# A change to a kernel

A Trainium2 kernel in raw Bass for eight cores. Each change is traced through the code before it is run; then its result is given, and at the end why.

## The inputs

From the reference program:

~~~python
D_MODEL = 1024
BATCH = 4
SEQ = 4096
DEPTH = 2
FOURIER_GROUPS = 4
FOURIER_GROUP_DIM = D_MODEL // 8
FOURIER_WIDTH = FOURIER_GROUPS * FOURIER_GROUP_DIM
DIFF_HEADS = 4
DIFF_QK_DIM = D_MODEL // 16
DIFF_V_DIM = 2 * DIFF_QK_DIM
DIFF_WIDTH = DIFF_HEADS * DIFF_V_DIM
DIFF_QK_WIDTH = DIFF_HEADS * 2 * DIFF_QK_DIM
EVEN_IN_WIDTH = FOURIER_WIDTH + 2 * DIFF_QK_WIDTH + DIFF_WIDTH
EVEN_MIX_WIDTH = FOURIER_WIDTH + DIFF_WIDTH
Q_BLOCK = 128
REL_BUCKETS = 32
REL_MAX_DIST = 128
SGU_CHUNK = 128
SGU_GROUPS = 8
SGU_WIDTH = D_MODEL
SGU_GROUP_DIM = SGU_WIDTH // SGU_GROUPS
D_FF = ((-(-8 * D_MODEL // 3) + 255) // 256) * 256
RMS_EPS = 1e-6
N_EVEN = (DEPTH + 1) // 2
N_ODD = DEPTH // 2
kernel_name = 'hybrid_fourier_diffattn_sgu_encoder'
def setup_inputs(seed: int = 0) -> dict:
    key = jax.random.key(seed)
    ks = jax.random.split(key, 20)
    f32 = jnp.float32
    nrm = lambda k, shape, scale: jax.random.normal(k, shape, f32) * scale
    gain = lambda k, shape: 1.0 + 0.02 * jax.random.normal(k, shape, f32)
    return {
        'x': jax.random.normal(ks[0], (BATCH, SEQ, D_MODEL), f32),
        'rel_bias_table': nrm(ks[1], (REL_BUCKETS, DIFF_HEADS), 0.5),
        'norm_mix_g': gain(ks[2], (DEPTH, D_MODEL)),
        'norm_ffn_g': gain(ks[3], (DEPTH, D_MODEL)),
        'even_w_in': nrm(ks[4], (N_EVEN, D_MODEL, EVEN_IN_WIDTH), D_MODEL ** -0.5),
        'even_w_out': nrm(ks[5], (N_EVEN, EVEN_MIX_WIDTH, D_MODEL), EVEN_MIX_WIDTH ** -0.5),
        'diff_lambda': nrm(ks[6], (N_EVEN, 4, DIFF_QK_DIM), 0.1),
        'diff_subln_g': gain(ks[7], (N_EVEN, DIFF_V_DIM)),
        'odd_w_uv': nrm(ks[8], (N_ODD, D_MODEL, 2 * SGU_WIDTH), D_MODEL ** -0.5),
        'odd_v_norm_g': gain(ks[9], (N_ODD, SGU_WIDTH)),
        'odd_w_s': nrm(ks[10], (N_ODD, SGU_GROUPS, SGU_CHUNK, SGU_CHUNK), SGU_CHUNK ** -0.5),
        'odd_b_s': gain(ks[11], (N_ODD, SGU_GROUPS, SGU_CHUNK)),
        'odd_w_out': nrm(ks[12], (N_ODD, SGU_WIDTH, D_MODEL), SGU_WIDTH ** -0.5),
        'ffn_w1': nrm(ks[13], (DEPTH, D_MODEL, D_FF), D_MODEL ** -0.5),
        'ffn_w3': nrm(ks[14], (DEPTH, D_MODEL, D_FF), D_MODEL ** -0.5),
        'ffn_w2': nrm(ks[15], (DEPTH, D_FF, D_MODEL), D_FF ** -0.5),
        'final_norm_g': gain(ks[16], (D_MODEL,)),
    }
~~~

## The kernel

This version passes the check below. Parts that the changes do not touch are left out, as marked.

~~~python
import math
import numpy as np
import ml_dtypes
from contextlib import ExitStack
import concourse.bass as bass
import concourse.mybir as mybir
from concourse.bass_utils import run_bass_kernel_spmd
F32 = mybir.dt.float32
BF16 = mybir.dt.bfloat16
I32 = mybir.dt.int32
AF = mybir.ActivationFunctionType
ALU = mybir.AluOpType
D = 1024
S = 4096
# ... lines 15 to 37 left out
class KB:
    def __init__(self, nc, es):
        self.nc = nc
        self.es = es
        self.eng = dict(pe=nc.tensor, act=nc.scalar, dve=nc.vector, pool=nc.gpsimd, sp=nc.sync)
        self.esem = {k: es.enter_context(nc.semaphore("e_" + k)) for k in self.eng}
# ... lines 44 to 46 left out
        self.load = dict(act=0.0, dve=0.0)
        self.regions = []
    def tile(self, name, lo, size):
        b = Buf(name)
        b.lo, b.hi = lo, lo + size
        b.over = [o for o in self.regions if o.lo < b.hi and b.lo < o.hi]
        self.regions.append(b)
        return b
    def place(self, lo, size, bufs):
        for b in bufs:
            b.lo, b.hi = lo, lo + size
        over = [o for o in self.regions if o.lo < lo + size and lo < o.hi]
        for b in bufs:
            b.over = over
        self.regions.extend(bufs)
        return bufs
    def retire(self, lo, size):
        self.regions = [o for o in self.regions if not (lo <= o.lo and o.hi <= lo + size)]
    def _wait(self, e, evs):
# ... lines 66 to 74 left out
        for key, (sem, val, _) in best.items():
            self.eng[e].wait_ge(sem, val)
# ... lines 77 to 94 left out
    def acquire(self, e, reads=(), writes=()):
# ... lines 96 to 100 left out
    def op(self, e, fn, reads=(), writes=()):
        self._wait(e, self._deps(reads, writes))
        ev = self._signal(e, fn())
        self._commit(ev, reads, writes)
        return ev
    def group(self, e, fns, reads=(), writes=(), acquire=True):
        if acquire:
            self._wait(e, self._deps(reads, writes))
        inst = None
        for fn in fns:
            inst = fn()
        ev = self._signal(e, inst)
        self._commit(ev, reads, writes)
        return ev
    def dma(self, q, out, in_, reads=(), writes=(), sembuf=None, waw=True):
        deps = self._deps(reads, writes)
        if not waw:
            ws = {id(b.w) for b in writes if b.w is not None}
            deps = [e for e in deps if id(e) not in ws]
        self._wait(q, deps)
        sb = sembuf if sembuf is not None else (writes[0] if writes else reads[0])
        if sb.sem is None:
            sb.key = "d%d" % len(self.dbufs)
            sb.sem = self.es.enter_context(self.nc.semaphore("s_" + sb.key))
            self.dbufs.append(sb)
        sb.cnt += 16
        self.eng[q].dma_start(out=out, in_=in_).then_inc(sb.sem, 16)
        ev = (sb.sem, sb.cnt, sb.key)
        self._commit(ev, reads, writes)
        return ev
    def barrier(self):
        evs = [(self.esem[e], self.ecnt[e], e) for e in self.eng if self.ecnt[e] > 0]
# ... lines 133 to 139 left out
def build():
# ... lines 141 to 144 left out
    w_in_d = din("w_in", [D, 2048])
# ... lines 146 to 167 left out
    with es:
        arena = es.enter_context(nc.sbuf_tensor("arena", [128, 207 * 512], BF16))
        psum = es.enter_context(nc.psum_tensor("psum", [128, 4096], F32))
        k = KB(nc, es)
        def view(off_kib, shape, dt):
            esz = 2 if dt == BF16 else 4
            n = 1
            for s_ in shape[1:]:
                n *= s_
            o = int(off_kib * 512)
            a = arena[:, o:o + n * esz // 2]
            if dt == F32:
                a = a.bitcast(F32)
            if len(shape) == 3:
                a = a.rearrange("p (a b) -> p a b", a=shape[1])
            elif len(shape) == 4:
                a = a.rearrange("p (a b c) -> p a b c", a=shape[1], b=shape[2])
            return a
        def bank(i, n=512):
            return psum[:, i * 512:i * 512 + n]
        def bank_bf(i):
            return psum[:, i * 512:(i + 1) * 512].bitcast(BF16)
        bankB = [Buf("bank%d" % i) for i in range(8)]
# ... lines 191 to 195 left out
        def evac(out, in_, reads, writes, scale=None, n=512, eng=None):
            e = eng or k.pick(0.25 + n / 1000.0)
            if e == "act":
                if scale is None:
                    return k.op("act", lambda: nc.scalar.copy(out=out, in_=in_), reads, writes)
                return k.op("act", lambda: nc.scalar.activation(out=out, in_=in_, func=AF.Copy, scale=float(scale)), reads, writes)
            if scale is None:
                return k.op("dve", lambda: nc.vector.tensor_copy(out=out, in_=in_), reads, writes)
            return k.op("dve", lambda: nc.vector.tensor_scalar(out=out, in0=in_, scalar1=float(scale), scalar2=None, op0=ALU.mult), reads, writes)
        ident = view(200, [128, 128], BF16)
        identf = view(200.25, [128, 128], F32)
        junk = view(201, [128, 1024], BF16)
        junkD = view(206, [128, 128], BF16)
        junkAB = Buf("junkA")
        junkDB = Buf("junkD")
# ... lines 211 to 216 stand in the diff
        gsubB = Buf("gsub")
        lamB = Buf("lam")
        bconstB = Buf("bconst")
        ss_ap = small[:, 0:8]
        rt_ap = small[:, 8:16]
        rstd_ap = small[:, 16:24]
# ... lines 223 to 244 left out
        def newton(st, n, inv_d, emit=None):
            SS, X, Y, T, sB = st
            SS, X, Y, T = SS[:, 0:n], X[:, 0:n], Y[:, 0:n], T[:, 0:n]
# ... lines 248 to 273 left out
        def nt_apply(stY, i, tile, gv, gvB, slot, slotB):
            st, Y = stY
            k.op("dve", lambda: nc.vector.scalar_tensor_tensor(out=slot, in0=hres[:, tile, :], scalar=Y[:, i:i + 1], in1=gv, op0=ALU.mult, op1=ALU.mult),
                 reads=list(hB[tile]) + [st[4], gvB], writes=[slotB])
# ... lines 278 to 290 left out
        def warm_pe(n):
            bi = next_bank()
            k.group("pe", [(lambda: nc.tensor.matmul(bank(bi, 256), lhsT=ident, rhs=warm, start=True, stop=True)) for _ in range(n)],
                    reads=[identB, warmB], writes=[bankB[bi]])
# ... lines 295 to 299 left out
        fT = view(133, [128, 4, 2048], BF16)
        aT = view(149, [128, 4, 2048], BF16)
        wzT = view(104.5, [128, 4, 1024], BF16)
# ... lines 303 to 310 left out
        Wzp = view(177, [128, 8, 512], BF16)
# ... lines 312 to 314 left out
        cheb = view(199, [128, 128], BF16)
        jrev = view(199.25, [128, 128], BF16)
        hnTB = k.place(0, 64, [Buf("hnT%d" % i) for i in range(32)])
        KTB = {h: k.place(64 + 8 * h, 8, [Buf("KT") for _ in range(8)]) for h in range(2)}
        QTB = {}
        QTB[0] = QTB[1] = k.place(80, 8, [Buf("QT") for _ in range(8)])
        VB = {0: k.place(88, 16.25, [Buf("V") for _ in range(16)])}
        onesB = [k.tile("ones0", 88, 16.25)]
        wzTB = k.tile("wzT", 104.5, 8)
# ... lines 324 to 328 left out
        WzpB = k.tile("Wzp", 177, 8)
# ... lines 330 to 332 left out
        constB = k.tile("fconst", 199, 0.5)
# ... lines 334 to 344 left out
                k.dma("sp", xt[g % 2][:, t, :], xv[:, tile_of(4 * g + t), :], reads=gate, writes=[xtB[g % 2][t]])
        k.dma("sp", gvec, gvecs_d[0:1, :].partition_broadcast(128), writes=[gvecB])
        load_x(0)
        for nm, dst, c0 in (("k", wk_s, 1024), ("v", wv_s, 1536), ("q", wq_s, 512)):
# ... lines 349 to 357 left out
        def squares(g):
            st = stat_set()
            for t in range(4):
                sumsq(st, t, xt[g % 2][:, t, :], [xtB[g % 2][t]])
            normY[g] = st
        def rstd(g):
            st = normY[g]
            normY[g] = (st, newton(st, 4, 1.0 / D))
        def apply(n):
            g, t = n // 4, n % 4
            st, Y = normY[g]
            k.op("dve", lambda: nc.vector.scalar_tensor_tensor(out=hn[n % 3], in0=xt[g % 2][:, t, :], scalar=Y[:, t:t + 1], in1=gvec, op0=ALU.mult, op1=ALU.mult),
                 reads=[xtB[g % 2][t], st[4], gvecB], writes=[hnB[n % 3]])
        def do_tr(n):
            if n >= 32:
                return
            tl = tile_of(n)
            bi = next_bank()
            bb = bank_bf(bi)
# ... lines 377 to 383 stand in the diff
                if (n + 2) % 4 == 3 and n // 4 + 2 < 8:
                    load_x(n // 4 + 2)
        squares(0)
        rstd(0)
        apply(0)
        apply(1)
# ... lines 390 to 396 stand in the diff
        def load_lam():
# ... lines 398 to 403 stand in the diff
                                                                op0=ALU.mult, op1=ALU.mult, accum_out=lsum[:, 1:2]), reads=[lamB, smallB], writes=[smallB, junkDB])
            k.op("act", lambda: nc.scalar.activation(out=lexp, in_=lsum, func=AF.Exp), reads=[smallB], writes=[smallB])
            k.op("dve", lambda: nc.vector.tensor_tensor(out=ltmp, in0=lexp[:, 1:2], in1=lexp[:, 0:1], op=ALU.subtract), reads=[smallB], writes=[smallB])
            k.op("dve", lambda: nc.vector.tensor_scalar(out=nlam, in0=ltmp, scalar1=-LAM_INIT0, scalar2=None, op0=ALU.add), reads=[smallB], writes=[smallB])
            k.op("dve", lambda: nc.vector.tensor_scalar(out=gsub, in0=gsub, scalar1=1.0 - LAM_INIT0, scalar2=None, op0=ALU.mult), reads=[gsubB], writes=[gsubB])
        def fold_wz(k0, k1):
# ... lines 410 to 422 stand in the diff
        for g in range(8):
            a1, a2 = pairs[g]
            step = a2 - a1
            own4 = hnT.rearrange("p k (f t c) -> p k f t c", f=2, t=16)
# ... lines 427 to 433 left out
            def proj_k(h):
                bi = next_bank()
                bk = bank(bi)
                k.group("pe", [(lambda kk=kk: nc.tensor.matmul(bk, lhsT=wk_s[:, kk, h * 128:(h + 1) * 128], rhs=own4[:, kk, :, a1:a2 + 1:step, :], start=(kk == 0), stop=(kk == 7)))
                               for kk in range(8)], reads=[wB["k"]] + gB, writes=[bankB[bi]])
                kv = KTh[h].rearrange("p (f t c) -> p f t c", f=2, t=16)[:, :, a1:a2 + 1:step, :]
                evac(kv, bk.rearrange("p (f t c) -> p f t c", f=2, t=2), [bankB[bi]], [KTB[h][g]], eng="act")
            def proj_q():
                bi = next_bank()
                bk = bank(bi)
                fns = []
                for h in range(2):
                    fns += [(lambda kk=kk, h=h: nc.tensor.matmul(bk[:, h * 256:(h + 1) * 256], lhsT=wq_s[:, kk, h * 128:(h + 1) * 128], rhs=own4[:, kk, 0, a1:a2 + 1:step, :], start=(kk == 0), stop=(kk == 7)))
                            for kk in range(8)]
                k.group("pe", fns, reads=[wB["q"]] + gB[0:2], writes=[bankB[bi]])
                qv = QT01.rearrange("p h (t c) -> p h t c", t=16)[:, :, a1:a2 + 1:step, :]
                evac(qv, bk.rearrange("p (h t c) -> p h t c", h=2, t=2), [bankB[bi]], [QTB[0][g]], scale=0.125, eng="act")
            def proj_v(f):
                bi = next_bank()
                bk = bank(bi)
                fns = []
                for t in range(2):
                    tl = 16 * f + pairs[g][t]
                    fns += [(lambda kk=kk, t=t, tl=tl: nc.tensor.matmul(bk[:, t * 256:(t + 1) * 256], lhsT=hnT[:, kk, tl * 128:(tl + 1) * 128], rhs=wv_s[:, kk, :], start=(kk == 0), stop=(kk == 7)))
                            for kk in range(8)]
                k.group("pe", fns, reads=[wB["v"]] + gB[2 * f:2 * f + 2], writes=[bankB[bi]])
                vv = Vp[0][:, 16 * f + a1:16 * f + a2 + 1:step, :, 0:128]
                evac(vv, bk.rearrange("p (t h e) -> p t h e", t=2, h=2), [bankB[bi]], [VB[0][2 * g + f]], eng="act")
# ... lines 462 to 480 left out
            def fold2(a):
# ... lines 482 to 484 left out
                bk = bank(bi)
                fns = [lambda: nc.tensor.matmul(bk, lhsT=jrev, rhs=up1, start=True, stop=(a == 0), skip_group_check=True)]
                rd = [constB, identB, up1B]
# ... lines 488 to 501 left out
                        fold2(a)
            n0 = 4 * (g + 1)
            if g > 0:
# ... lines 505 to 515 stand in the diff
                fold_wz(0, 2)
            do_tr(n0 + 2)
            if g == 7:
                fourier_cols(6)
                even_odd(7)
            proj_v(1)
# ... lines 522 to 528 left out
                fourier_cols(7)
            elif g > 0:
                fourier_cols(g - 1)
# ... lines 532 to 543 stand in the diff
                    if it_.get("pre") is not None:
                        it_["pre"]()
# ... lines 546 to 553 stand in the diff
                    k.acquire("pe", reads=it_["rd"], writes=[bankB[it_["b"]]])
# ... lines 555 to 565 stand in the diff
                    fstate["cur"] = None
                    it_["fin"](it_["b"])
                    if one or not flush:
                        return
                else:
                    for f in fns:
                        f()
# ... lines 573 to 579 stand in the diff
        rowt = view(125, [128, 4, 512], BF16)
        fTB = [k.tile("fT", 133, 16) for _ in range(4)]
        tabB = [k.tile("tabc", 153, 8), k.tile("tabs", 189, 8)]
        rowtB = k.tile("rowt", 125, 4)
        osls = (slice(0, 2048, 4), slice(2, 2048, 4), slice(1, 1024, 2), slice(1025, 2048, 2))
        k.dma("sp", rowt[0:1], rowt_d, writes=[rowtB])
# ... lines 586 to 589 left out
        def dft_item(c, fi):
# ... lines 591 to 593 left out
            T_ = ct if fi < 2 else st_
            fns = [(lambda b, a=a: nc.tensor.matmul(bank(b), lhsT=Zf[:, base + a, l0:l0 + 128], rhs=T_[:, a, :], start=(a == 0), stop=False, skip_group_check=True)) for a in range(8)]
            rd = [tabB[0] if fi < 2 else tabB[1], rowtB, rowB] + ZfB[base:base + 8]
# ... lines 597 to 599 left out
            else:
                rl, rr = (rowd, 2) if fi < 2 else (rowb, 3)
                fns.append(lambda b: nc.tensor.matmul(bank(b), lhsT=rl[0:1, l0:l0 + 128], rhs=rowt[0:1, rr, :], start=False, stop=True, skip_group_check=True))
            if fi == 2:
                rd.append(tabB[0])
                fns += [(lambda b, a=a: nc.tensor.matmul(bank(b)[0:4, :], lhsT=Zf[:, base + a, 256:260], rhs=ct[:, a, :], start=False, stop=False, skip_group_check=True)) for a in range(8)]
                rl2, rr2 = (rowb, c) if c < 2 else (rowd, 2)
# ... lines 607 to 613 stand in the diff
            for fi in (0, 1, 2):
                fq.append(dft_item(c, fi))
            if c < 3:
                fq.append(load_item(lambda c=c: load_tab(c + 1, 0)))
# ... lines 618 to 635 stand in the diff
            onesB.append(k.tile("ones1", 116.5, 16.25))
            k.op("dve", lambda: nc.vector.memset(Vp[1][:, :, :, 128:129], 1.0), writes=[onesB[1]])
            for b_ in VB[1]:
                b_.over = [onesB[1]]
        def kq_item(w_, wn, h, dst, dstB, j, scale):
            fns = [(lambda b, kk=kk: nc.tensor.matmul(bank(b), lhsT=w_[:, kk, :], rhs=hnT[:, kk, j * 512:(j + 1) * 512], start=(kk == 0), stop=(kk == 7))) for kk in range(8)]
            it_ = mm_item(fns, hnTB[4 * j:4 * j + 4], None)
            def load():
# ... lines 644 to 647 left out
        def v_item(tp):
            fns = []
            for t in range(2):
                tl = 2 * tp + t
                fns += [(lambda b, kk=kk, t=t, tl=tl: nc.tensor.matmul(bank(b)[:, t * 256:(t + 1) * 256], lhsT=hnT[:, kk, tl * 128:(tl + 1) * 128], rhs=wv23[:, kk, :], start=(kk == 0), stop=(kk == 7)))
                        for kk in range(8)]
            it_ = mm_item(fns, hnTB[2 * tp:2 * tp + 2], None)
            it_["unit"] = 0.5
            def load():
                it_["rd"] = it_["rd"] + [HB["v"]]
            it_["load"] = load
# ... lines 659 to 675 stand in the diff
            KTB[3] = k.place(64, 8, [Buf("KT") for _ in range(8)])
            QTB[3] = k.place(80, 4, [Buf("QT") for _ in range(4)])
        def load_outproj():
# ... lines 679 to 685 stand in the diff
            def comb(fi, half):
# ... lines 687 to 723 stand in the diff
        EB = view(181.25, [128, 1152], F32)
        EBo = view(185.75, [128, 512], F32)
        a_t = view(187.75, [128, 512], BF16)
        Pn = view(197, [128, 1024], BF16)
        PB = [k.tile("P%d" % i, 165 + 2 * i, 2) for i in range(4)]
# ... lines 729 to 731 left out
        EBB = k.tile("EB", 181.25, 4.5)
        EBoB = k.tile("EBo", 185.75, 2)
        a_tB = k.tile("a_t", 187.75, 1)
        ATB = {}
# ... lines 736 to 738 left out
        Lq = [psum[:, 0:1024], psum[:, 1024:2048]]
        iters = [(h_, qc_) for h_ in range(2) for qc_ in range(4)] + [(2, 0), (2, 1), (3, 0), (3, 1), (2, 2), (3, 2), (2, 3), (3, 3)]
        step_of = {it_: 32 * i for i, it_ in enumerate(iters)}
# ... lines 742 to 747 left out
        for qc_ in range(4):
            near_at = {p_: kt_ for kt_, p_ in NEAR_POS[qc_]}
            far = [kt_ for kt_ in range(32) if kt_ not in near_at.values()]
# ... lines 751 to 762 stand in the diff
            sched.setdefault(G, []).append(fn)
        for i_, (h_, qc_) in enumerate(iters):
# ... lines 765 to 778 stand in the diff
            if h < 2:
                return KTB[h][group_of[kt % 16]]
            return KTB[h][kt // 4]
        def qbufs(h, qc):
# ... lines 783 to 789 left out
        def qk(G):
            h, qc = iters[G // 32]
# ... lines 792 to 798 left out
        def softmax_tile(G):
            h, qc = iters[G // 32]
            kt = orders[qc][G % 32]
            pb = G % 4
            i = G % 2
            LBs = [bankB[2 * i], bankB[2 * i + 1]]
            ebB = None
            if kt < 16:
                dl = kt * 128 - qc * 512
                if -255 < dl < 639:
                    eb, ebB = EB[:, 512 - dl:1024 - dl], EBB
                else:
                    col = 3 * h + (1 if dl >= 639 else 0)
# ... lines 812 to 819 stand in the diff
                k.op("act", lambda: nc.scalar.activation(out=Tn.rearrange("p m q -> p (m q)"), in_=Lq[i], func=AF.Exp), reads=LBs, writes=[TnB])
                k.op("dve", lambda: nc.vector.tensor_tensor(out=Pn.rearrange("p (m q) -> p m q", m=2), in0=Tn, in1=eb.unsqueeze(1).to_broadcast([128, 2, 512]), op=ALU.mult),
                     reads=[TnB, ebB], writes=[PnB])
            return ebB is not None
        def av(G, near=False):
            it = G // 32
            h, qc = iters[it]
            pos = G % 32
            kt = orders[qc][pos]
            P_, PB_ = (Pn, PnB) if near else (Pb[G % 4], PB[G % 4])
            rd = [PB_, vbuf(h, kt), onesB[h // 2]]
            def mm(idx):
                c0 = 2048 + (idx // 3) * 512 + (idx % 3) * 129
# ... lines 833 to 851 left out
        def epi_ops(it):
# ... lines 853 to 857 left out
            st = stat_set()
# ... lines 859 to 867 left out
            Y = newton(st, 4, 1.0 / 128, emit=lambda fn: d(fn, [st[4]], [st[4]]))
# ... lines 869 to 872 left out
            def queue_tr():
                fns = [(lambda b, q_=q_: nc.tensor.transpose(out=bank_bf(b)[:, q_ * 128:(q_ + 1) * 128], in_=a_t[:, q_ * 128:(q_ + 1) * 128], identity=ident)) for q_ in range(4)]
                it_ = mm_item(fns, [a_tB, identB], None)
                it_["unit"] = 0.3
                def load():
                    if qc == 0:
                        ATB_r = k.place(149 + 4 * h, 4, [Buf("aT") for _ in range(4)])
                        for q_ in range(4):
                            ATB[(h, q_)] = ATB_r[q_]
                it_["load"] = load
# ... lines 883 to 895 stand in the diff
                op_ = mq.pop(0)
                if op_ is not None:
                    op_()
                n_ -= 1
        hn2 = [view(o_, [128, 1024], BF16) for o_ in (112, 114, 198)]
        gvF = view(100, [128, 1024], F32)
# ... lines 902 to 909 left out
        NX = {}
        w2sem = Buf("w2sem")
        def load_gain(idx):
            k.dma("sp", gvF, gvecs_d[idx:idx + 1, :].partition_broadcast(128), writes=[NX["gvFB"]])
        def load_w13(l, jp, sl):
            cs = slice(jp * 256, (jp + 1) * 256)
            k.dma("pool", w13[sl][:, 0, :, :], w1_d[l][:, cs].rearrange("(k p) c -> p k c", p=128), writes=[NX["w13B"][sl][0]])
# ... lines 917 to 925 stand in the diff
                trd.add(t)
            it_["fin"] = fin
            return it_
        trd = set()
        def ffn0_prep():
            NX["gvFB"] = k.tile("gvF", 100, 4)
            load_gain(1)
            NX["hnTB"] = k.place(84, 16, [Buf("hnT_") for _ in range(8)])
# ... lines 934 to 959 stand in the diff
        for c in range(NC_):
            G = g_now[0] = 2 * c
            near = []
            for g_ in (G, G + 1):
                for fn in sched.pop(g_, ()):
                    fn()
                near.append(softmax_tile(g_))
            if c + 1 < NC_:
                if G + 2 == step_of[(2, 0)]:
                    force_until(lambda: VB[1][15].w is not None and KTB[2][7].w is not None)
                if G + 2 == step_of[(3, 0)]:
                    force_until(lambda: 3 in KTB and KTB[3][7].w is not None)
# ... lines 972 to 979 stand in the diff
            if near[0]:
                pend.append(G)
# ... lines 982 to 1004 stand in the diff
            if bank_rr[0] % 2:
                bank_rr[0] += 1
            i = bank_rr[0] % 8
            bank_rr[0] += 2
            return i
        def ffn(l, up_hook=None, pre_down1=None, down1_hook=None, warm_pairs=1):
# ... lines 1011 to 1013 left out
            hnTB_, hn2B = NX["hnTB"], NX["hn2B"]
            pair_ctr = [0]
            w2_next = [0]
            def load_pair():
# ... lines 1018 to 1021 left out
                for _ in range(2):
                    if i >= 1 and w2_next[0] < NJ:
# ... lines 1024 to 1026 left out
                        k.dma("pool", W2[j], w2_d[l][j * 128:(j + 1) * 128, :], writes=[W2B[j]], sembuf=w2sem)
# ... lines 1028 to 1054 left out
            def down(blk, hook=None):
                for t in range(8):
# ... lines 1057 to 1059 left out
                    for half in range(2):
                        bi = next_bank()
                        hs_ = slice(half * 512, (half + 1) * 512)
                        k.group("pe", [(lambda j=j: nc.tensor.matmul(bank(bi), lhsT=GT[:, j, t * 128:(t + 1) * 128], rhs=W2[j][:, hs_], start=(j == 0), stop=(j == NJ - 1)))
                                       for j in range(NJ)], reads=[GTB[j][t // 4] for j in range(NJ)] + W2B, writes=[bankB[bi]])
                        k.op("dve", lambda: nc.vector.tensor_tensor(out=hres[:, tile, hs_], in0=bank(bi), in1=hres[:, tile, hs_], op=ALU.add),
                             reads=[bankB[bi]], writes=[hB[tile][half]])
            box = {}
            def up_hook0(n_):
# ... lines 1069 to 1074 stand in the diff
                if t >= 1:
                    nt_tr(hn2[(t - 1) % 3], hn2B[(t - 1) % 3], t - 1, hnT_, hnTB_)
            up(0, up_hook0)
            down(0, hook1)
            nt_tr(hn2[7 % 3], hn2B[7 % 3], 7, hnT_, hnTB_)
# ... lines 1080 to 1112 left out
        for cb, off in ((0, 148), (1, 160)):
# ... lines 1114 to 1116 left out
        for kk in range(8):
            k.dma("pool", w_o1[kk], w_out1_d[kk * 128:(kk + 1) * 128, :], writes=[w_o1B[kk]], sembuf=w_o1B[0])
# ... lines 1119 to 1138 left out
        hnTB_, hn2B = NX["hnTB"], NX["hn2B"]
# ... lines 1140 to 1234 left out
                k.dma("sp", out_d[tile * 128:(tile + 1) * 128, :], FN["ot"][i], reads=[FN["otB"][i]], writes=[FN["stB"][i]])
        NX["hn2B"][2] = k.tile("hn2c", 198, 2)
# ... lines 1237 to 1241 left out
    half, max_exact = 16, 8
# ... lines 1243 to 1265 left out
    cheb = np.concatenate([np.cos(ang(np.arange(65))), np.sin(ang(np.arange(1, 64)))], axis=1) / math.sqrt(128.0)
# ... lines 1267 to 1270 left out
    return dict(dft=bf(dft), rowt=bf(rowt), cheb=bf(cheb), jrev=bf(jrev))
# ... lines 1272 to 1323 left out
        per_half.append(dict(wown=wown, woth=woth, bconst=bc, **_CONST_CACHE[hf]))
# ... lines 1325 to 1347 left out
~~~

## The check

Each version is built for the chip and then run in the instruction-level simulator with its race detector on. The run must end, and the outputs must be finite and agree with the reference within bounds. A version can fail by a data race, a semaphore race, a deadlock, NaN or inf, wrong values, a read of memory that it has not written, or a refusal by the build. The simulator fills memory that was never written with NaN and refuses most reads of bytes that still belong to an earlier tile. The race detector takes semaphore waits and drains, with what follows from them, as order. Queue order serves between TensorE's matmuls and transposes, except in the row-tile case below; on another engine it does not order a compute instruction's write after an earlier compute instruction's read, whatever the distance. It also counts as data races, when nothing orders them, two engines on one PSUM bank and 32-partition quadrant, reads included; two matmuls from different row tiles of one tiling mode into one bank and quadrant; and two Pool instructions in which different Q7 cores both read or both write the same 16 partitions, the cores being counted from each operand's start partition. A wait on an engine's compute instruction covers its earlier compute instructions. Most reads of SBUF or PSUM bytes last written under another tensor's name are refused, padding included.

## Change 1, to the kernel above

~~~diff
--- before.py
+++ after.py
@@ -211,6 +211,7 @@
         small = view(203, [128, 256], F32)
         gsub = view(204, [128, 128], F32)
         lam_sb = view(204.5, [128, 256], F32)
+        nbias = small[:, 40:44]
         bconst = view(205.5, [128, 12], F32)
         identB = Buf("ident")
         smallB = Buf("small")
@@ -377,7 +378,7 @@
             k.group("pe", [(lambda kk=kk: nc.tensor.transpose(out=bb[:, kk * 128:(kk + 1) * 128], in_=hn[n % 3][:, kk * 128:(kk + 1) * 128], identity=ident))
                            for kk in range(8)], reads=[hnB[n % 3], identB], writes=[bankB[bi]])
             evac(hnT[:, :, tl * 128:(tl + 1) * 128], bb.rearrange("p (a b) -> p a b", a=8), [bankB[bi]], [hnTB[tl]], eng=("act" if n % 2 else "dve"))
-            if n + 2 < 32:
+            if n + 2 < 32 and n not in (2, 3, 6, 7):
                 if (n + 2) % 4 == 0:
                     rstd((n + 2) // 4)
                 apply(n + 2)
@@ -390,7 +391,6 @@
         warm_pe(24)
         do_tr(0)
         do_tr(1)
-        squares(1)
         do_tr(2)
         warm_pe(6)
         do_tr(3)
@@ -398,6 +398,11 @@
             k.dma("sp", lam_sb, lam_d.partition_broadcast(128), writes=[lamB])
             k.dma("sp", gsub, subg_d.partition_broadcast(128), writes=[gsubB])
             k.dma("sp", bconst, bconst_d, writes=[bconstB])
+            for h in range(4):
+                k.op("dve", lambda: nc.vector.tensor_scalar(out=bconst[:, 3 * h:3 * h + 2], in0=bconst[:, 3 * h:3 * h + 2], scalar1=bconst[:, 3 * h + 2:3 * h + 3], scalar2=None, op0=ALU.subtract),
+                     reads=[bconstB], writes=[bconstB])
+                k.op("dve", lambda: nc.vector.tensor_scalar(out=nbias[:, h:h + 1], in0=bconst[:, 3 * h + 2:3 * h + 3], scalar1=-1.0, scalar2=None, op0=ALU.mult),
+                     reads=[bconstB], writes=[bconstB])
             k.op("dve", lambda: nc.vector.scalar_tensor_tensor(out=junkD[:, 0:64], in0=lam_sb[:, 0:64], scalar=1.0, in1=lam_sb[:, 64:128],
                                                                 op0=ALU.mult, op1=ALU.mult, accum_out=lsum[:, 0:1]), reads=[lamB], writes=[smallB, junkDB])
             k.op("dve", lambda: nc.vector.scalar_tensor_tensor(out=junkD[:, 64:128], in0=lam_sb[:, 128:192], scalar=1.0, in1=lam_sb[:, 192:256],
@@ -410,13 +415,12 @@
             for kk in range(k0, k1):
                 bi = next_bank()
                 bk = bank(bi)
-                k.group("pe", [(lambda g=g: nc.tensor.matmul(bk[:, g * 128:(g + 1) * 128], lhsT=wzT[:, g, kk * 128:(kk + 1) * 128], rhs=cheb, start=True, stop=True))
-                               for g in range(4)], reads=[wzTB, constB], writes=[bankB[bi]])
-                bg = bk.rearrange("p (g c) -> p g c", g=4)
-                e = "act" if kk % 2 else "dve"
-                evac(Wzp[:, kk, 0:256].rearrange("p (g c) -> p g c", g=4), bg[:, :, 0:64], [bankB[bi]], [WzpB], eng=e)
-                evac(Wzp[:, kk, 256:260], bg[:, :, 64], [bankB[bi]], [WzpB], eng=e)
-                evac(Wzp[:, kk, 260:512].rearrange("p (g c) -> p g c", g=4), bg[:, :, 65:128], [bankB[bi]], [WzpB], eng=e)
+                fns = []
+                for g in range(4):
+                    for o_, c0, cn in ((64 * g, 0, 64), (256 + g, 64, 1), (260 + 63 * g, 65, 63)):
+                        fns.append(lambda g=g, o_=o_, c0=c0, cn=cn: nc.tensor.matmul(bk[:, o_:o_ + cn], lhsT=wzT[:, g, kk * 128:(kk + 1) * 128], rhs=cheb[:, c0:c0 + cn], start=True, stop=True))
+                k.group("pe", fns, reads=[wzTB, constB], writes=[bankB[bi]])
+                evac(Wzp[:, kk, :], bk, [bankB[bi]], [WzpB], eng="act" if kk % 2 else "dve")
             if k1 == 8:
                 k.op("dve", lambda: nc.vector.memset(Zf[:, :, 260:264], 0.0), writes=ZfB)
         raw_slot = {}
@@ -505,11 +509,34 @@
                 even_odd(g - 1)
             if g == 2:
                 load_lam()
+            if g == 0:
+                proj_k(0)
+                proj_k(1)
+                proj_v(0)
+                proj_v(1)
+                proj_q()
+                squares(1)
+                rstd(1)
+                apply(4)
+                apply(5)
+                warm_pe(12)
+                for t in range(4):
+                    do_tr(4 + t)
+                continue
             proj_k(0)
-            do_tr(n0)
-            proj_k(1)
-            if g + 2 < 8:
-                squares(g + 2)
+            if g == 1:
+                squares(2)
+                rstd(2)
+                apply(8)
+                apply(9)
+                proj_k(1)
+                squares(3)
+                do_tr(8)
+            else:
+                do_tr(n0)
+                proj_k(1)
+                if g + 2 < 8:
+                    squares(g + 2)
             do_tr(n0 + 1)
             proj_v(0)
             if g == 1:
@@ -532,12 +559,13 @@
         def mm_item(fns, rd, fin, load=None):
             return dict(fns=fns, rd=rd, fin=fin, load=load)
         fq = []
-        fstate = dict(cur=None, i=0, credit=0.0, post=None)
-        def pump(rate, flush=False, cap=5, floor=0, one=False):
-            fstate["credit"] = max(min(fstate["credit"] + rate, 12.0), float(floor))
-            room = cap
-            while flush or (fstate["credit"] >= 1.0 and room >= 1):
+        fstate = dict(cur=None, i=0, skip=0, done=0.0)
+        def pump(n, flush=False, one=False):
+            while flush or n >= 1:
                 if fstate["cur"] is None:
+                    if fstate["skip"] > 0 and not flush:
+                        fstate["skip"] -= 1
+                        return
                     if not fq:
                         return
                     it_ = fq.pop(0)
@@ -546,8 +574,7 @@
                     if it_["load"] is not None:
                         it_["load"]()
                     if not it_["fns"]:
-                        if not flush:
-                            fstate["credit"] -= it_.get("cost", 0.0)
+                        fstate["skip"] = it_.get("skip", 0)
                         continue
                     it_["b"] = next_bank() if flush else 7
                     fstate["cur"], fstate["i"] = it_, 0
@@ -555,11 +582,10 @@
                 it_ = fstate["cur"]
                 u_ = it_.get("unit", 1.0)
                 i, n_ = fstate["i"], len(it_["fns"])
-                m_ = n_ - i if flush else min(n_ - i, max(1, int(min(fstate["credit"], room) / u_)))
+                m_ = n_ - i if flush else min(n_ - i, max(1, int(n / u_)))
                 fns = [(lambda f=f: f(it_["b"])) for f in it_["fns"][i:i + m_]]
-                if not flush:
-                    fstate["credit"] -= m_ * u_
-                    room -= m_ * u_
+                n -= m_ * u_
+                fstate["done"] += m_ * u_
                 fstate["i"] = i + m_
                 if fstate["i"] == n_:
                     k.group("pe", fns, reads=it_["rd"], writes=[bankB[it_["b"]]], acquire=False)
@@ -573,7 +599,8 @@
         def force_until(cond):
             n_ = 0
             while not cond():
-                pump(8.0, cap=8)
+                fstate["skip"] = 0
+                pump(8)
                 n_ += 1
                 assert n_ < 2000
         tabs = [view(153, [128, 8, 512], BF16), view(189, [128, 8, 512], BF16)]
@@ -607,7 +634,7 @@
                 fns.append(lambda b: nc.tensor.matmul(bank(b)[0:4, :], lhsT=rl2[0:1, 256:260], rhs=rowt[0:1, rr2, :], start=False, stop=True, skip_group_check=True))
             return mm_item(fns, rd, lambda b: evac(fT[:, fi, osls[c]], bank(b), [bankB[b]], [fTB[fi]], eng="dve"))
         def wait_item(n):
-            return dict(fns=[], rd=[], fin=None, load=None, cost=float(n))
+            return dict(fns=[], rd=[], fin=None, load=None, skip=n)
         def load_item(fn):
             return dict(fns=[], rd=[], fin=None, load=fn)
         for c in range(4):
@@ -618,18 +645,22 @@
             fq.append(dft_item(c, 3))
             if c < 3:
                 fq.append(load_item(lambda c=c: load_tab(c + 1, 1)))
-                fq.append(wait_item(2))
-        wk2 = view(189, [128, 8, 128], BF16)
-        wq2 = view(191, [128, 8, 128], BF16)
-        wv23 = view(193, [128, 8, 256], BF16)
+                fq.append(wait_item(1))
+        wk2 = view(129, [128, 8, 128], BF16)
+        wq2 = view(131, [128, 8, 128], BF16)
+        wv23 = view(189, [128, 8, 256], BF16)
         wk3 = view(163, [128, 8, 128], BF16)
         wq3 = view(161, [128, 8, 128], BF16)
         HB = {}
+        def load_w(nm, dst, off, sz, c0, cn):
+            HB[nm] = k.tile("w" + nm, off, sz)
+            k.dma("pool", dst, w_in_d[:, c0:c0 + cn].rearrange("(k p) c -> p k c", p=128), writes=[HB[nm]])
+        load_w("k2", wk2, 129, 2, 1024 + 256, 128)
+        load_w("q2", wq2, 131, 2, 512 + 256, 128)
+        load_w("k3", wk3, 163, 2, 1024 + 384, 128)
+        load_w("q3", wq3, 161, 2, 512 + 384, 128)
         def load_half_b():
-            for nm, dst, off, sz, c0, cn in (("k2", wk2, 189, 2, 1024 + 256, 128), ("q2", wq2, 191, 2, 512 + 256, 128), ("v", wv23, 193, 4, 1536 + 256, 256),
-                                             ("k3", wk3, 163, 2, 1024 + 384, 128), ("q3", wq3, 161, 2, 512 + 384, 128)):
-                HB[nm] = k.tile("w" + nm, off, sz)
-                k.dma("pool", dst, w_in_d[:, c0:c0 + cn].rearrange("(k p) c -> p k c", p=128), writes=[HB[nm]])
+            load_w("v", wv23, 189, 4, 1536 + 256, 256)
             KTB[2] = k.place(104.5, 8, [Buf("KT") for _ in range(8)])
             QTB[2] = k.place(112.5, 4, [Buf("QT") for _ in range(4)])
             VB[1] = k.place(116.5, 16.25, [Buf("V") for _ in range(16)])
@@ -659,17 +690,17 @@
             it_["fin"] = lambda b: evac(Vp[1][:, 2 * tp:2 * tp + 2, :, 0:128], bank(b).rearrange("p (t h e) -> p t h e", t=2, h=2), [bankB[b]], [VB[1][tp]], eng="dve")
             return it_
         fq.append(load_item(load_half_b))
-        fq.append(wait_item(10))
         for j in range(4):
             fq.append(kq_item(wq2, "q2", 2, QTh[2], lambda: QTB[2], j, 0.125))
         for j in range(8):
             fq.append(kq_item(wk2, "k2", 2, KTh[2], lambda: KTB[2], j, None))
+        for j in range(8):
             fq.append(v_item(2 * j))
             fq.append(v_item(2 * j + 1))
         hres = view(0, [128, 16, 1024], F32)
         w_oa = view(72, [128, 4, 1024], BF16)
         w_of = view(189, [128, 4, 1024], BF16)
-        wfs = [view(48 + 4 * i, [128, 1024], F32) for i in range(4)]
+        wfs = [view(84 + 4 * i, [128, 1024], F32) for i in range(4)]
         OP = {}
         hB = [[Buf("h") for _ in range(2)] for _ in range(16)]
         def start_k3():
@@ -679,7 +710,7 @@
             OP["wa"] = k.tile("w_oa", 72, 8)
             OP["wf"] = k.tile("w_of", 189, 8)
             k.dma("pool", w_oa, w_out0_d[512:1024, :].rearrange("(k p) c -> p k c", p=128), writes=[OP["wa"]])
-            sB = [k.tile("wfs%d" % i, 48 + 4 * i, 4) for i in range(4)]
+            sB = [k.tile("wfs%d" % i, 84 + 4 * i, 4) for i in range(4)]
             def ld(fi):
                 for i in range(2):
                     k.dma("sp", wfs[2 * (fi % 2) + i], wfo_d[i, fi * 128:(fi + 1) * 128, :], writes=[sB[2 * (fi % 2) + i]])
@@ -687,37 +718,48 @@
                 hs_ = slice(half * 512, (half + 1) * 512)
                 k.op("dve", lambda: nc.vector.tensor_tensor(out=w_of[:, fi, hs_], in0=wfs[2 * (fi % 2)][:, hs_], in1=wfs[2 * (fi % 2) + 1][:, hs_], op=(ALU.add if fi < 2 else ALU.subtract)),
                      reads=sB[2 * (fi % 2):2 * (fi % 2) + 2], writes=[OP["wf"]])
-            def ld_res(t):
-                xo = x.rearrange("(n p) d -> p n d", p=128)
-                k.place(4 * t, 4, hB[t])
-                k.dma("sp", hres[:, t, :], xo[:, t, :], writes=hB[t])
             g0 = g_now[0]
             ld(0)
-            at(g0 + 2, lambda: ld(1))
+            ld(1)
             for fi in range(4):
                 for half in range(2):
-                    at(g0 + 16 + 12 * fi + 4 * half, lambda fi=fi, half=half: comb(fi, half))
+                    at(g0 + 10 + 12 * fi + 4 * half, lambda fi=fi, half=half: comb(fi, half))
                 if fi < 2:
-                    at(g0 + 22 + 12 * fi, lambda fi=fi: ld(fi + 2))
-            for t in range(16):
-                at(g0 + (5 + 3 * t if t < 12 else 58 + 3 * (t - 12)), lambda t=t: ld_res(t))
-        def op_item(t, half):
+                    at(g0 + 16 + 12 * fi, lambda fi=fi: ld(fi + 2))
+        def ld_res(t):
+            xo = x.rearrange("(n p) d -> p n d", p=128)
+            k.place(4 * t, 4, hB[t])
+            k.dma("sp", hres[:, t, :], xo[:, t, :], writes=hB[t])
+        def load_residual():
+            for t in range(4):
+                ld_res(t)
+            for t in range(4, 16):
+                at(g_now[0] + 3 * (t - 3), lambda t=t: ld_res(t))
+        opdone = set()
+        def op_item(t, half, part):
             hs_ = slice(half * 512, (half + 1) * 512)
-            fns = [(lambda b, kk=kk: nc.tensor.matmul(bank(b), lhsT=(fT[:, kk, t * 128:(t + 1) * 128] if kk < 4 else aT[:, kk - 4, t * 128:(t + 1) * 128]),
-                                                      rhs=(w_of[:, kk, hs_] if kk < 4 else w_oa[:, kk - 4, hs_]), start=(kk == 0), stop=(kk == 7))) for kk in range(8)]
+            fns = [(lambda b, kk=kk: nc.tensor.matmul(bank(b), lhsT=(fT if part == 0 else aT)[:, kk, t * 128:(t + 1) * 128],
+                                                      rhs=(w_of if part == 0 else w_oa)[:, kk, hs_], start=(kk == 0), stop=(kk == 3))) for kk in range(4)]
             it_ = mm_item(fns, None, None)
             def load():
-                it_["rd"] = fTB + [ATB[(h_, t // 4)] for h_ in range(4)] + [OP["wa"], OP["wf"]]
+                it_["rd"] = fTB + [OP["wf"]] if part == 0 else [ATB[(h_, t // 4)] for h_ in range(4)] + [OP["wa"]]
             it_["load"] = load
-            it_["fin"] = lambda b: k.op("dve", lambda: nc.vector.tensor_tensor(out=hres[:, t, hs_], in0=bank(b), in1=hres[:, t, hs_], op=ALU.add),
-                                        reads=[bankB[b]], writes=[hB[t][half]])
+            def fin(b):
+                k.op("dve", lambda: nc.vector.tensor_tensor(out=hres[:, t, hs_], in0=bank(b), in1=hres[:, t, hs_], op=ALU.add),
+                     reads=[bankB[b]], writes=[hB[t][half]])
+                opdone.add((t, half, part))
+            it_["fin"] = fin
             return it_
         for j in range(4):
             fq.append(kq_item(wq3, "q3", 3, QTh[3], lambda: QTB[3], j, 0.125))
         fq[-4]["pre"] = start_k3
         for j in range(8):
             fq.append(kq_item(wk3, "k3", 3, KTh[3], lambda: KTB[3], j, None))
-        fq.append(load_item(load_outproj))
+        fq.append(load_item(load_residual))
+        fq.append(wait_item(4))
+        for t in range(16):
+            for half in range(2):
+                fq.append(op_item(t, half, 0))
         Pb = [view(165 + 2 * i, [128, 1024], BF16) for i in range(4)]
         Tn = view(173, [128, 2, 512], F32)
         Osb = view(177, [128, 8 * 129], F32)
@@ -751,12 +793,12 @@
             orders.append([near_at[p_] if p_ in near_at else far.pop(0) for p_ in range(32)])
         def load_eb(h):
             k.dma("sp", EB, wown_d[:, h, :], writes=[EBB])
-        def exp_eb():
-            k.op("act", lambda: nc.scalar.activation(out=EB, in_=EB, func=AF.Exp), reads=[EBB], writes=[EBB])
+        def exp_eb(h):
+            k.op("act", lambda: nc.scalar.activation(out=EB, in_=EB, func=AF.Exp, bias=nbias[:, h:h + 1], scale=1.0), reads=[EBB, bconstB], writes=[EBB])
         def load_ebo(h, i_):
             k.dma("sp", EBo, woth_d[:, h, i_, :], writes=[EBoB])
-        def exp_ebo():
-            k.op("act", lambda: nc.scalar.activation(out=EBo, in_=EBo, func=AF.Exp), reads=[EBoB], writes=[EBoB])
+        def exp_ebo(h):
+            k.op("act", lambda: nc.scalar.activation(out=EBo, in_=EBo, func=AF.Exp, bias=nbias[:, h:h + 1], scale=1.0), reads=[EBoB, bconstB], writes=[EBoB])
         sched = {}
         g_now = [0]
         def at(G, fn):
@@ -765,14 +807,15 @@
             if i_ == 0 or iters[i_ - 1][0] != h_:
                 if i_ > 0:
                     at(32 * i_ - 3, lambda h_=h_: load_eb(h_))
-                at(32 * i_ + 6, exp_eb)
+                at(32 * i_ + 6, lambda h_=h_: exp_eb(h_))
         oth_uses = sorted((step_of[(h_, qc_)] + p_, h_, OTH_NEAR[(kt_, qc_)]) for h_ in range(4) for qc_ in (0, 3) for kt_, p_ in NEAR_POS[qc_] if kt_ >= 16)
         prev_ = None
         for G_, h_, i_ in oth_uses:
             if prev_ is not None:
                 at(prev_ + 2, lambda h_=h_, i_=i_: load_ebo(h_, i_))
-            at(max((prev_ or 0) + 8, G_ - 8), exp_ebo)
+            at(max((prev_ or 0) + 8, G_ - 8), lambda h_=h_: exp_ebo(h_))
             prev_ = G_
+        at(step_of[(2, 0)] + 2, load_outproj)
         load_eb(0)
         load_ebo(0, 2)
         def kbuf(h, kt):
@@ -812,8 +855,10 @@
             elif (kt, qc) in OTH_NEAR:
                 eb, ebB = EBo, EBoB
             else:
-                col = 3 * h + 2
-            if ebB is None:
+                col = None
+            if ebB is None and col is None:
+                k.op("act", lambda: nc.scalar.activation(out=Pb[pb], in_=Lq[i], func=AF.Exp), reads=LBs, writes=[PB[pb]])
+            elif ebB is None:
                 k.op("act", lambda: nc.scalar.activation(out=Pb[pb], in_=Lq[i], func=AF.Exp, bias=bconst[:, col:col + 1], scale=1.0),
                      reads=LBs + [bconstB], writes=[PB[pb]])
             else:
@@ -883,13 +928,13 @@
                 it_["fin"] = lambda b: evac(aT[:, h, qc * 512:(qc + 1) * 512], bank_bf(b)[:, 0:512], [bankB[b]], [ATB[(h, qc)]], eng="dve")
                 fq.insert(0, it_)
                 if h == 3:
-                    fq.extend([op_item(t, half) for t in range(4 * qc, 4 * qc + 4) for half in range(2)])
+                    its = [op_item(t, half, 1) for t in range(4 * qc, 4 * qc + 4) for half in range(2)]
                     if qc == 1:
-                        fq.append(load_item(ffn0_prep))
+                        its.append(load_item(ffn0_prep))
+                    fq[1:1] = its
             ops.extend([None] * 6)
             ops.append(queue_tr)
             return ops
-        RATE = 3.3
         NC_ = 256
         def drain(n_):
             while mq and n_ > 0:
@@ -917,9 +962,9 @@
             k.dma("pool", w13[sl][:, 1, :, :], w3_d[l][:, cs].rearrange("(k p) c -> p k c", p=128), writes=[NX["w13B"][sl][1]])
         def place_w13(sl):
             NX.setdefault("w13B", [None, None])[sl] = [k.tile("w1_%d" % sl, w13_off[sl], 4), k.tile("w3_%d" % sl, w13_off[sl] + 4, 4)]
-        def nt_tr_item(i, t):
-            fns = [(lambda b, kk=kk: nc.tensor.transpose(out=bank_bf(b)[:, kk * 128:(kk + 1) * 128], in_=hn2[i][:, kk * 128:(kk + 1) * 128], identity=ident)) for kk in range(8)]
-            it_ = mm_item(fns, [NX["hn2B"][i], identB], None)
+        def nt_tr_item(t):
+            fns = [(lambda b, kk=kk: nc.tensor.transpose(out=bank_bf(b)[:, kk * 128:(kk + 1) * 128], in_=junk[:, kk * 128:(kk + 1) * 128], identity=ident)) for kk in range(8)]
+            it_ = mm_item(fns, [junkAB, identB], None)
             it_["unit"] = 0.25
             def fin(b):
                 evac(hnT_[:, :, t * 128:(t + 1) * 128], bank_bf(b).rearrange("p (a b) -> p a b", a=8), [bankB[b]], [NX["hnTB"][t]], eng="dve")
@@ -934,26 +979,24 @@
             st = stat_set(dedicated=2 + nt_ctr[0] % 2)
             nt_ctr[0] += 1
             g0 = g_now[0]
+            assert all((t, h_, p_) in opdone for t in range(8) for h_ in range(2) for p_ in range(2))
             for i in range(8):
                 at(g0 + 4 + 3 * i, lambda i=i: sumsq(st, i, hres[:, i, :], hB[i]))
             box = {}
             def root():
                 box["Y"] = newton(st, 8, 1.0 / D, emit=lambda fn: mq.append(lambda: k.op("dve", fn, reads=[st[4]], writes=[st[4]])))
             at(g0 + 30, root)
-            g1 = max(g0 + 44, step_of[(3, 3)] + 1)
             def first():
-                NX["hn2B"] = [k.tile("hn2a", 112, 2), k.tile("hn2b", 114, 2)]
                 place_w13(0)
                 load_w13(0, 0, 0)
-            at(g1, first)
+            at(max(g0, step_of[(3, 3)] + 1), first)
             def one(t):
-                drain(1000)
-                if t >= 2:
-                    force_until(lambda: t - 2 in trd)
-                nt_apply((st, box["Y"]), t, t, gvF, NX["gvFB"], hn2[t % 2], NX["hn2B"][t % 2])
-                at(g_now[0] + 2, lambda: fq.insert(0, nt_tr_item(t % 2, t)))
+                if t >= 1:
+                    force_until(lambda: t - 1 in trd)
+                nt_apply((st, box["Y"]), t, t, gvF, NX["gvFB"], junk, junkAB)
+                fq.insert(0, nt_tr_item(t))
             for t in range(8):
-                at(g1 + 1 + 3 * t, lambda t=t: one(t))
+                at(g0 + 48 + 4 * t, lambda t=t: one(t))
         qk(0)
         qk(1)
         pend = []
@@ -972,8 +1015,11 @@
                 qk(G + 2)
                 qk(G + 3)
             first = c % 16 == 0
+            goal = 400.0 * c / 126 if c < 128 else 400.0 + 96.0 * (c - 128) / 31
+            n_ = 4 if c >= 160 or fstate["done"] < goal else 3
             if first:
-                pump(RATE, floor=4)
+                pump(4)
+            n_ += 2 * (1 - len(pend) - (not near[0]))
             for g_ in pend:
                 av(g_, near=True)
             pend = []
@@ -982,23 +1028,22 @@
             else:
                 av(G)
             if not first:
-                pump(RATE)
+                pump(n_)
             assert not near[1]
             av(G + 1)
             if c % 16 == 15:
                 drain(1000)
                 epi0()
                 mq.extend([None] * 3 + epi_ops(c // 16))
-            drain(2 if near[0] else 4)
+            drain(3)
         while sched:
             g_ = min(sched)
             g_now[0] = g_
             for fn in sched.pop(g_):
                 fn()
         place_w13(1)
-        NX["hn2B"].append(k.tile("hn2c", 198, 2))
-        while fq or fstate["cur"] is not None:
-            pump(0, flush=True, one=True)
+        NX["hn2B"] = [k.tile("hn2a", 112, 2), k.tile("hn2b", 114, 2), k.tile("hn2c", 198, 2)]
+        force_until(lambda: len(trd) == 8)
         drain(1000)
         npair = NJ // 2
         def next_pair():
@@ -1069,6 +1114,7 @@
                 if up_hook is not None:
                     up_hook(n_)
                 if n_ == 24:
+                    assert not fq and fstate["cur"] is None
                     box["st"] = nt_stats(list(range(8, 16)))
             def hook1(t):
                 nt_apply(box["st"], t, 8 + t, gvF, NX["gvFB"], hn2[t % 3], hn2B[t % 3])
~~~

### Trace

1. Hunks in order.
- `nbias = small[:, 40:44]`: four new fp32 columns.
- `do_tr`: no `rstd`/`apply` for n in 2, 3, 6, 7. `squares(1)` leaves the prologue.
- `load_lam`: `bconst` made relative to column `3h+2`, and `nbias` written.
- `fold_wz`: 12 matmuls per bank, one evacuation.
- Loop over g: g=0 and g=1 reordered, g=0 ends in `continue`.
- `pump`: credit replaced by `n`, `skip`, `done`. `force_until` clears `skip`.
- Half-B weights: `wk2` to 129, `wq2` to 131, `wv23` to 189. k2, q2, k3, q3 load before the loop. The wait of 10 goes, and the v items follow all k2 items.
- Output projection: `wfs` to 84..100, `ld_res` split off, `op_item` split in two parts with `opdone`.
- `exp_eb`/`exp_ebo` take a bias. Far-other tiles use no bias. `load_outproj` at step 258.
- `nt_tr_item` and `one` use `junk`. Main loop pacing and tail changed.

2. Bias algebra. Far-own columns become `b - b_other`, EB becomes `exp(w - b_other)`, and far-other tiles use plain `Exp`. All logits of a head shift by one constant, which softmax cancels. The subtract writes columns 3h, 3h+1 and reads 3h+2, so it does not touch its own scalar. `nbias` is written under `bconstB`, and `exp_eb` reads `bconstB`. Operands are fp32 SBUF `[128, 1]` scalars. Whether another name uses `small[:, 40:44]` is in left-out lines.

3. Norm pipeline. At g=0: do_tr(0..3) have run, then `squares(1)`, `rstd(1)`, `apply(4)` to hn[1], `apply(5)` to hn[2]. do_tr(4) applies 6 to hn[0], do_tr(5) applies 7 to hn[1] after 4 was transposed and loads x group 3. do_tr(6), do_tr(7) apply nothing. At g=1: apply 8 to hn[2], 9 to hn[0], whose earlier tiles 5 and 6 are transposed. do_tr(8) applies 10, do_tr(9) applies 11 and loads group 4 into xt[0] after its last reader. do_tr(10) does `rstd(3)` after `squares(3)`. No tile is skipped or doubled, and `load_x` sits at n%4 == 1, which the skip list never names. The sequence closes.

4. `fold_wz`. Outputs are columns 64g..64g+63, 256+g, and 260+63g..322+63g. For g=3 the last ends at 512, so 256+4+252 = 512 columns are covered once. Each matmul has `start=True` and nothing accumulates. The Trainium skill's PSUM page says the first-matmul flag clears bits, not data, so neighbouring columns survive. This closes.

5. `pump`. A non-flush call ends on a finished item, an empty queue, a skip or n below 1. Load items `continue`, so with skip 0 the next item starts in the same call. Units before step 256: 9+9+17+8 = 43 for c = 0 and 1, 9+9+18+9 = 45 for c = 2 and 3, together 176. Then q2 32, k2 64, v 16 items × 8 = 128, total 400, against `goal` 400 at c=126. `force_until` makes up any rest.

6. New place of `wk2` and `wq2`. `load_w("k2", wk2, 129, 2, ...)` covers KiB 129..131 and `load_w("q2", wq2, 131, 2, ...)` covers 131..133, written before the attention loop. Then `load_half_b` does `VB[1] = k.place(116.5, 16.25, ...)`, which spans 116.5..132.75. These ranges overlap. Question: does anything write the V region before the q2 and k2 items have read their weights? The v evacuations come after all k2 items, and each waits on its own TensorE group, which follows the k2 matmuls in TensorE order. Those writes close.

7. The other writer. Inside `load_half_b`, right after the placement, stand `onesB.append(k.tile("ones1", 116.5, 16.25))` and `k.op("dve", lambda: nc.vector.memset(Vp[1][:, :, :, 128:129], 1.0), writes=[onesB[1]])`. `load_half_b` is queued before the four q2 items. The view line of `Vp[1]` is left out, but its buffers and ones tile are both placed at 116.5 with 16.25 KiB. Taking rows of 129 bf16 (the `av` column step), a tile of two heads takes 516 B. The offset of `wk2` in the region is 12.5 KiB = 12800 B. The ones element of tile 24, head 1 lies at 24·516+258+256 = 12898 B, inside `wk2`. The `wq2` offset is 14848 B. Tile 28, head 1 gives 28·516+514 = 14962 B, which is byte 114 of `wq2`, kk=0, column 57. A row of 130 would shift the positions but still put ones from the last tiles into both ranges.

8. Is the memset ordered with the q2 matmuls? The ones tile is created last, so its `over` holds `wk2` and `wq2`, and the memset waits for their DMAs. The reverse link does not exist: `wq2`'s `over` was made earlier, without `ones1`. The first q2 item waits for hnT tiles, HB["q2"] (the DMA) and bank 7. Bank 7's last user is the evacuation of the c=3, fi=3 DFT item on VectorE, issued before the memset, so waiting for it does not cover the memset. The item follows in the same `pump` call, since `wait_item(10)` is gone and `load_item` sets skip to 0. Even that wait would have ordered nothing by semaphore.

9. Consequence. The kk=0 matmul of the first q2 item reads the column that the memset writes, on TensorE against VectorE, with no wait either way: an unordered read and write of the same SBUF bytes. If the memset lands first, whole weight columns of 128 partitions become 1.0. Weights have std 1/32, so such q/k components reach about sqrt(128) = 11 where 1 is usual, and head 2 comes out wrong. No schedule is both ordered and right: the k2 items, later on, read ones on any schedule.

10. Remaining places. `wfs` at 84..100 overlaps QT head 1 and Vp[0]. `load_outproj` runs at 258, after the last head-1 `av` at G=255, and the tiles wait on those regions. `w_of` at 189 overlaps `wv23`, whose readers are forced done by G=254. hres loads follow the last k3 item in the queue. `op_item` parts each add four products to hres through `hB`, so order does not matter. `junk` transposes are guarded by `junkAB` and `force_until`.

11. Weighing. One fault stands: the ones memset of `Vp[1]` lands in `wk2`/`wq2`, which now share its bytes. The race with the first q2 matmuls is met first and does not depend on timing for a detector that counts only waits and drains. Behind it lie wrong values for head 2. The forecast is a data race.

Verdict before the run: it fails with a data race (chance of passing: 5 in 100).

### Result

The version failed with a data race.

~~~text
RaceCondition: Single-core race (core 0)
READ(arena) without proper synchronization with prior op WRITE(arena) which is DVE instruction #376, but this READ is only synchronized with DVE instructions through #375.
Prior Instruction I-4710 : DVE Memset out=[dt.bfloat16@arena_set+59776:[[105984, 128], [130, 64]]] mode=Const constant=16256  update:S[e_dve]++1
Current Instruction I-4714 :  PE Matmult out=[dt.float32@psum_set+3584:[[4096, 128], [1, 512]]] in=[dt.bfloat16@arena_set:[[105984, 128], [1, 512]], dt.bfloat16@arena_set+67072:[[105984, 128], [1, 128]]] start_tensor_calc=True stop_tensor_calc=False tile_size=(128, 128) tile_position=(0, 0) 
~~~

## Trying a fix

Steps 7 to 9 found this: DVE #376 is the ones memset, row step 130, and the PE read at 67072 is `wq2`, whose column 114 (67186) it hits. The repair must issue the memset after the last k2 item; moving it keeps both preloads.

~~~diff
--- before.py
+++ after.py
@@ -665,4 +665,5 @@
             QTB[2] = k.place(112.5, 4, [Buf("QT") for _ in range(4)])
             VB[1] = k.place(116.5, 16.25, [Buf("V") for _ in range(16)])
+        def start_v():
             onesB.append(k.tile("ones1", 116.5, 16.25))
             k.op("dve", lambda: nc.vector.memset(Vp[1][:, :, :, 128:129], 1.0), writes=[onesB[1]])
@@ -695,4 +696,5 @@
         for j in range(8):
             fq.append(kq_item(wk2, "k2", 2, KTh[2], lambda: KTB[2], j, None))
+        fq.append(load_item(start_v))
         for j in range(8):
             fq.append(v_item(2 * j))
~~~

`ones1` is now placed and filled after all q2 and k2 groups are committed, so its overlap list should make the memset wait for those reads. The v evacuations come later and keep their link to `onesB[1]`. No unit count or space changes. A hidden risk is `one(t)`, which lost its `drain(1000)`: Newton operations may still stand in `mq` when `nt_apply` reads `Y`. That would give wrong values and keeps the chance moderate. Chance of passing: 66 in 100.

The patched version passed the check.

The run confirms the cure, though not on a chip: the memset now follows the last k2 group, an order that rests on the left-out `_deps`. It gives up only the early memset. "The repair must issue the memset after the last k2 item" is too strong: weights held clear of the V region would also do. The forecast's risk in `one(t)` did not show; nothing tested that hunk alone.

## Why change 1 failed

The rule comes from the message: a read on another engine needs a wait that covers the earlier write to its bytes. In the first passing kernel `wk2` and `wq2` stood at 189 and 191, clear of the memset.

A run on a chip could go wrong too: the Trainium skill's overview page calls unsynchronised access a real hazard, and 15 ones (7 in `wq2`, 8 in `wk2`) per partition would replace weights. Not run.

The trace in hindsight. Steps 6 to 8 decided it: the overlap, the memset ahead of the q2 items, and no wait from `wq2` to `ones1`.

Step 7 is false in "rows of 129 bf16" and "a tile of two heads takes 516 B": the step is 130, so 520 B, as 16640 B over 32 tiles also gives. Hence 12898 should be 12996, 14962 should be 15076, and "byte 114 of `wq2`, kk=0, column 57" should be byte 228, column 114. Tiles 24 and 28 stay right, and the step's own fallback to 130 holds.

Steps 5, 8 and 9 rested on left-out lines: a DFT branch, `_deps`, the k2 items' evacuation. The message settles the missing wait; what the k2 items would have read in the failing version was not run. Step 5's total of 400 also leaves out the `queue_tr` transposes, 4 × 0.3 = 1.2 units an iteration, which `done` counts too; its conclusion does not depend on them.

To carry over. When a weight buffer is moved into bytes that a later placement claims, check every write issued at that placement, small memsets included, against the reads still queued, and not only the main data writes.
